# A change to a kernel

A Trainium2 kernel in Tile for eight cores. Each change is traced through the code before it is run; then its result is given, and at the end why.

## The inputs

From the reference program:

~~~python
D_MODEL = 2048
BATCH = 1
SEQ = 256
DEPTH = 1
MIX_WIDTH = D_MODEL
FOURIER_WIDTH = MIX_WIDTH // 2
N_FOURIER_GROUPS = 4
FOURIER_GROUP_DIM = FOURIER_WIDTH // N_FOURIER_GROUPS
ATTN_WIDTH = MIX_WIDTH - FOURIER_WIDTH
HEAD_DIM = 128
N_HEADS = ATTN_WIDTH // HEAD_DIM
WINDOW_DILATIONS = ((128, 1), (512, 4), (2048, 16))
D_FF = 4 * D_MODEL
IN_WIDTH = FOURIER_WIDTH + 3 * ATTN_WIDTH
RMS_EPS = 1e-6
kernel_name = "hybrid_fourier_dilated_alibi_block"
_drawn_inputs = setup_float32
def setup_float32(seed: int = 0) -> dict:
    key = jax.random.key(0)
    ks = jax.random.split(key, 10)
    f32 = jnp.float32
    x = jax.random.normal(ks[0], (BATCH, SEQ, D_MODEL), f32)
    norm_mix_g = 1.0 + 0.02 * jax.random.normal(ks[1], (DEPTH, D_MODEL), f32)
    w_in = jax.random.normal(ks[2], (DEPTH, D_MODEL, IN_WIDTH), f32) * D_MODEL ** -0.5
    w_fourier = jax.random.normal(ks[3], (DEPTH, N_FOURIER_GROUPS, FOURIER_GROUP_DIM, FOURIER_GROUP_DIM), f32) * FOURIER_GROUP_DIM ** -0.5
    w_out = jax.random.normal(ks[4], (DEPTH, MIX_WIDTH, D_MODEL), f32) * MIX_WIDTH ** -0.5
    norm_mlp_g = 1.0 + 0.02 * jax.random.normal(ks[5], (DEPTH, D_MODEL), f32)
    w_up = jax.random.normal(ks[6], (DEPTH, D_MODEL, D_FF), f32) * D_MODEL ** -0.5
    w_down = jax.random.normal(ks[7], (DEPTH, D_FF, D_MODEL), f32) * D_FF ** -0.5
    norm_final_g = 1.0 + 0.02 * jax.random.normal(ks[8], (D_MODEL,), f32)
    return {"x": x, "norm_mix_g": norm_mix_g, "w_in": w_in, "w_fourier": w_fourier,
            "w_out": w_out, "norm_mlp_g": norm_mlp_g, "w_up": w_up, "w_down": w_down,
            "norm_final_g": norm_final_g}
def setup_float32(seed=0):
    import zlib
    import numpy as np
    out = dict(_drawn_inputs(seed))
    spreads = {}
    factors = {'norm_mix_g': 4.899, 'norm_mlp_g': 3.251, 'norm_final_g': 2.863}
    for name, (base, spread) in spreads.items():
        noise = np.random.default_rng([zlib.crc32(name.encode()), seed]).standard_normal(out[name].shape)
        drawn = base * np.exp(spread * noise) if base else spread * noise
        out[name] = __import__('jax').numpy.asarray(drawn.astype(out[name].dtype))
    for name, factor in factors.items():
        out[name] = (out[name] * factor).astype(out[name].dtype)
    return out
def setup_inputs():
    return {k: jnp.asarray(v).astype(jnp.bfloat16) for k, v in setup_float32(0).items()}
~~~

## The kernel

This version passes the check below.

~~~python
import math
from contextlib import ExitStack
import ml_dtypes
import numpy as np
import concourse.bass as bass
from concourse import mybir
from concourse.libnrt import logical_to_physical_core_id, PhysicalAddress
from concourse.replica_groups import get_dma_mask_from_physical
F32 = mybir.dt.float32
BF16 = mybir.dt.bfloat16
ALU = mybir.AluOpType
ACTF = mybir.ActivationFunctionType
AX = mybir.AxisListType
ENG = mybir.EngineType
EPS = 1e-6
SEQ = 256
ACT_SET = 6
GROUPS = [list(range(8))]
def input_shard_spec():
    c8 = ("core_a", "core_b", "hbm")
    cols = ("hbm", "core_a", "core_b")
    return {
        "x": (None, None, "hbm"),
        "norm_mix_g": (None, "hbm"),
        "w_in": (None, "hbm", None),
        "w_fourier": (None, ("core_a", "core_b"), None, "hbm"),
        "w_out": (None, None, cols),
        "norm_mlp_g": (None, cols),
        "w_up": (None, None, c8),
        "w_down": (None, c8, None),
    }
def _tables():
    s = np.arange(SEQ)
    ang = 2.0 * np.pi * ((s[:, None] * s[None, :]) % SEQ) / SEQ
    cs = np.stack([np.cos(ang) / 16.0, np.sin(ang) / 16.0], axis=1)
    cs = cs[:128]
    dist = np.abs(s[:, None] - s[None, :])
    count = (dist <= 64).astype(np.float64) + (dist % 4 == 0) + (dist % 16 == 0)
    bias = np.empty((8, 128, 2, SEQ))
    for h in range(8):
        b = np.where(count > 0, (2.0 ** -(h + 1)) * dist, 1e30)
        bias[h] = b.reshape(2, 128, SEQ).transpose(1, 0, 2)
    count = count.reshape(2, 128, SEQ).transpose(1, 0, 2)
    bf = ml_dtypes.bfloat16
    return (
        np.ascontiguousarray(cs).astype(bf),
        np.ascontiguousarray(bias).astype(bf),
        np.ascontiguousarray(count).astype(np.uint8),
    )
def kernel(tc, ins, outs):
    nc = tc.nc
    with (
        tc.sbuf_pool(name="sb", bufs=1) as sb,
        tc.psum_pool(name="ps", bufs=1) as ps,
    ):
        _body(tc, nc, ins, outs[0], sb, ps)
def _body(tc, nc, ins, out, sb, ps):
    pe, act, dve, pool, sp = nc.tensor, nc.scalar, nc.vector, nc.gpsimd, nc.sync
    def T(shape, name, dtype=BF16):
        return sb.tile(shape, dtype, name=name)
    def P(bank, shape, dtype=F32):
        return ps.tile(shape, dtype, name=f"p{bank}", tag=f"bank{bank}")
    def after(dma, *insts):
        for i in insts:
            tc.add_manual_dep(
                dma.ins,
                i.ins.name,
                mybir.DependencyInfo(mybir.DependencyClass.Sync, mybir.DependencyReason.DATA),
                reason="load pacing",
            )
        return dma
    cs_d, bias_d, cnt_d = (
        nc.inline_tensor(t, name=n) for t, n in zip(_tables(), ("cs_tab", "bias_tab", "cnt_tab"))
    )
    x = T([128, 2, 1024], "x")
    xT = T([128, 8, SEQ], "xT")
    grow = T([32, 128], "grow")
    gT = T([128, 10], "gT", F32)
    ident = T([128, 128], "ident")
    ident32 = T([128, 128], "ident32", F32)
    ones = T([128, 128], "ones")
    ones32 = T([128, 128], "ones32", F32)
    wq, wk, wu_, wv = (T([128, 8, 256], n) for n in ("wq", "wk", "wu_", "wv"))
    bias = T([128, 2, SEQ], "bias")
    cnt = T([128, 2, SEQ], "cnt", mybir.dt.uint8)
    cs = T([128, 2, 2, SEQ], "cs")
    wf = T([128, 2, 128], "wf")
    wo = T([128, 16, 256], "wo")
    wup = T([128, 2, 4, 2, 1024], "wup")
    wdn = T([128, 4, 8, 512], "wdn")
    g3 = T([64, 512], "g3")
    ssp = T([128, 4], "ssp", F32)
    ssall = T([128, 8, 4], "ssall", F32)
    r_q = T([128, SEQ], "r_q", F32)
    r_k = T([128, SEQ], "r_k", F32)
    r_u = T([128, 2, SEQ], "r_u")
    r_v = T([128, 2, 128], "r_v")
    yf_all = T([128, 8, SEQ], "yf_all")
    ya_all = T([128, 8, SEQ], "ya_all")
    hg_all = [T([128, 8, SEQ], f"hg_all{i}") for i in range(2)]
    ss2_all = T([128, 8, 2], "ss2_all", F32)
    hsel = T([128, 2, 2048], "hsel")
    rs = [T([128, 512], f"part{c}") for c in range(4)]
    dn0 = T([128, 2048], "dn0")
    f0 = T([64, 512], "f0")
    FIN = ((0, 256), (256, 512))
    fin = [[T([64, 8, b - a], f"fin{t}{a}") for a, b in FIN] for t in range(2)]
    shared1 = [ssall, r_q, r_k, r_u, r_v, yf_all, ya_all, *hg_all]
    rdy_all = T([128, 8, 2], "rdy_all")
    shared2 = [ss2_all, rdy_all, f0, *rs, *fin[0], *fin[1]]
    NAMES1 = ["ss", "q", "k", "u", "v", "yf0", "yf1", "ya0", "ya1", "h00", "h01", "h1"]
    NAMES2 = ["ss2", "rdy", "half0", "rs0", "rs1", "rs2", "rs30", "rs31", "rs32", "f00", "f01", "f10", "f11", "f12", "f13"]
    S = {}
    def exchanges(names, shared, sources=()):
        S.clear()
        S.update((n, i) for i, n in enumerate(names))
        return tc.collective(
            replica_groups=GROUPS, shared_outs=[t[:] for t in shared],
            shared_ins=[t[:] for t in sources], sems=len(names),
        )
    with tc.manual_schedule(), ExitStack() as stack:
        cc = stack.enter_context(exchanges(NAMES1, shared1))
        def gather(name, dst, src, wait=True):
            inc = cc.remote_dma_broadcast_einops(
                dst, src, remote_sem=cc.sems[S[name]], repeat="R p f -> S p R f"
            )
            if wait:
                cc.wait_inc(cc.sems[S[name]], inc, acquire=[dst])
            return inc
        def a2a(name, dst, src, pattern):
            return cc.remote_dma_broadcast_einops(
                dst, src, remote_sem=cc.sems[S[name]], rearrange=pattern
            )
        chain = []
        def ld(out_, in_, *gates, depth=0):
            i = sp.dma_start(out=out_, in_=in_)
            g = list(gates)
            if depth and len(chain) >= depth:
                g.append(chain[-depth])
            after(i, *g)
            chain.append(i)
            return i
        act.add_instruction(
            mybir.InstLoadActFuncSet(act_func_set_id=ACT_SET, name=nc.get_next_instruction_name())
        )
        xv = ins["x"][0].rearrange("(t p) (h d) -> h p t d", p=128, h=2)
        sp.dma_start(out=x[:, :, 0:512], in_=xv[0])
        act.dma_start(out=x[:, :, 512:1024], in_=xv[1])
        act.dma_start(out=grow[0:8, :], in_=ins["norm_mix_g"].rearrange("o (k p) -> (o k) p", p=128))
        pid_s = sp.partition_id()
        pair_s = sp.snap(pid_s // 2)
        wi = ins["w_in"][0].rearrange("(k p) c -> p k c", p=128)
        wov = ins["w_out"][0].rearrange("(k p) c -> p k c", p=128)
        wupv = ins["w_up"][0].rearrange("(h q c p) f -> p c q h f", h=2, q=4, c=2, p=128)
        wdv = ins["w_down"][0].rearrange("(k p) (c n) -> p c k n", p=128, c=4)
        def load_w(tile, base, *gates, k=slice(0, 8), **kw):
            return ld(tile[:, k, :], wi[:, k, bass.ds(pair_s * 256 + base, 256)], *gates, **kw)
        def load_wo(q, *gates, **kw):
            ld(wo[:, q * 4:q * 4 + 4, :], wov[:, q * 4:q * 4 + 4, :], *gates, **kw)
        def load_up(c, q, h, *gates, **kw):
            ld(wup[:, c, q, h, :], wupv[:, c, q, h, :], *gates, **kw)
        KH = (slice(0, 4), slice(4, 8))
        for kh in KH:
            load_w(wq, 1024, k=kh)
        g3r = T([4, 512], "g3r")
        grow2 = T([2, 128], "grow2")
        sp.dma_start(out=grow2[:], in_=ins["norm_mlp_g"].rearrange("o (k p) -> (o k) p", p=128))
        sp.dma_start(out=g3r[:], in_=ins["norm_final_g"].rearrange("(c f) -> c f", c=4))
        warm = T([128, 512], "warm")
        dve.memset(warm[:], 0.0)
        def fill(bank, n, cols=512):
            p = P(bank, [128, 512])
            for _ in range(n):
                pe.matmul(p[:, 0:cols], lhsT=warm[:, 0:128], rhs=warm[:, 0:cols], start=True, stop=True)
        fill(7, 5)
        pool.memset(ones32[:], 1.0)
        epst = T([128, 1], "epst", F32)
        dve.memset(epst[:], EPS)
        dve.memset(ones[:], 1.0)
        pid_v = dve.partition_id()
        par_v = dve.snap(pid_v % 2)
        oth_v = dve.snap((pid_v + 1) % 2)
        quart_v = dve.snap(pid_v // 2)
        pool.affine_select(
            out=ident32[:], in_=ones32[:], pattern=[[-1, 128]], compare_op=ALU.is_equal,
            fill=0.0, base=0, channel_multiplier=1,
        )
        dve.tensor_copy(ident[:], ident32[:])
        sel = T([128, 68], "sel")
        dve.memset(sel[:], 0.0)
        e16 = T([128, 16], "e16", F32)
        dve.tensor_reduce(e16[:], ident32[:].rearrange("p (r a) -> p a r", a=16), AX.X, ALU.add)
        dve.tensor_copy(sel[:].rearrange("p (a c) -> p a c", c=4)[:, 0:16, 3], e16[:])
        b16 = T([64, 16], "b16", F32)
        dve.tensor_reduce(b16[:], ident32[0:64, 0:64].rearrange("p (a c) -> p a c", c=4), AX.X, ALU.add)
        e4 = T([4, 16, 4], "e4")
        dve.tensor_copy(e4[:], ident[0:4, 0:4].rearrange("p (o c) -> p o c", o=1).to_broadcast([4, 16, 4]))
        gsum = T([64, 16, 4], "gsum", F32)
        dve.tensor_copy(gsum[:], b16[:].rearrange("p (a o) -> p a o", o=1).to_broadcast([64, 16, 4]))
        def inv_sqrt(dst, ssum):
            n = dst.shape[0]
            act.activation(dst[:], ssum[:], ACTF.Ln, scale=1.0 / 2048.0, bias=epst[0:n, :])
            act.activation(dst[:], dst[:], ACTF.Exp, scale=-0.5)
        scr = T([128, 1024], "scr")
        scr2 = T([128, 1024], "scr2")
        def sq_act(t, h):
            act.activation(
                scr[:, 0:512], x[:, t, h * 512:(h + 1) * 512], ACTF.Square,
                accum_out=ssp[:, 2 * h + t:2 * h + t + 1],
            )
        gps = P(6, [128, 16], BF16)
        xps = [P(0, [128, 4, SEQ], BF16), P(1, [128, 2, SEQ], BF16), P(2, [128, 2, SEQ], BF16)]
        xps_k = [xps[0][:, k, :] for k in range(4)] + [xps[1 + k // 2][:, k % 2, :] for k in range(4)]
        def xtrans(k):
            for t in range(2):
                pe.transpose(
                    xps_k[k][:, t * 128:(t + 1) * 128], x[:, t, k * 128:(k + 1) * 128], ident[:]
                )
        def xt_dve(k):
            return dve.tensor_scalar(xT[:, k, :], xps_k[k], gT[:, k:k + 1], None, ALU.mult)
        for k in range(4):
            xtrans(k)
        g_tr = pe.transpose(gps[:, 0:8], grow[0:8, :], ident[0:8, 0:8])
        for k in range(4, 8):
            xtrans(k)
        def sq_dve(t, h):
            return dve.scalar_tensor_tensor(
                scr2[:, 0:512], x[:, t, h * 512:(h + 1) * 512], 1.0, x[:, t, h * 512:(h + 1) * 512],
                ALU.mult, ALU.mult, accum_out=ssp[:, 2 * h + t:2 * h + t + 1],
            )
        for h in range(2):
            sq_act(0, h)
            sq_ev = sq_dve(1, h)
        gather("ss", ssall[:], ssp[:])
        dve.tensor_copy(gT[:, 0:8], gps[:, 0:8])
        for k in range(4):
            xt_dve(k)
        for k in range(4, 8):
            act.activation(xT[:, k, :], xps_k[k], ACTF.Copy, scale=gT[:, k:k + 1])
        load_w(wk, 2048, g_tr, k=KH[0])
        load_w(wk, 2048, k=KH[1])
        for kh in KH:
            load_w(wu_, 0, k=kh, depth=4)
        ld(wf[:], ins["w_fourier"][0, 0].rearrange("(k p) e -> p k e", p=128), depth=4)
        ld(cs[:, 0], cs_d[:], depth=4)
        ld(bias[:], bias_d[bass.ds(pid_s, 1)].rearrange("o p t k -> (o p) t k"), depth=4)
        sst = T([128, 4], "sst", F32)
        dve.tensor_tensor(sst[:], ssall[:, 0, :], ssall[:, 1, :], ALU.add)
        dve.tensor_tensor(sst[:, 0:2], sst[:, 0:2], sst[:, 2:4], ALU.add)
        inv = T([128, 2], "inv", F32)
        inv_sqrt(inv, sst[:, 0:2])
        dinv = T([128, 2, 128], "dinv", F32)
        dve.tensor_scalar(dinv[:, 0, :], ident32[:], inv[:, 0:1], None, ALU.mult)
        act.activation(dinv[:, 1, :], ident32[:], ACTF.Copy, scale=inv[:, 1:2])
        xres = T([128, 2, 256], "xres")
        dve.tensor_copy(xres[:], x[:, :, bass.ds(quart_v * 256, 256)])
        KO = (0, 1, 2, 3, 4, 5, 6, 7)
        def proj_j(p, w, j, ks=KO):
            for k in ks:
                i = pe.matmul(
                    p[:, j, :], lhsT=w[:, k, j * 128:(j + 1) * 128], rhs=xT[:, k, :],
                    start=(k == 0), stop=(k == 7),
                )
            return i
        def send(*items):
            for arm in tc.SwitchCoreId([ENG.Pool], n=128):
                base = arm.logical - arm.logical % 8
                rank = arm.logical % 8
                peer = logical_to_physical_core_id(base + (rank ^ 1))
                pa = PhysicalAddress.from_phys(peer)
                mask = get_dma_mask_from_physical(arm.pa.phys, peer)
                for name, dst, src in items:
                    cc.remote_dma(
                        dst[:], src(1 - rank % 2), remote_sem=cc.sems[S[name]],
                        pid=pa.pnc, routing_id=pa.rid, dma_engine_mask=mask,
                    )
            for name, dst, _ in items:
                cc.wait_inc(cc.sems[S[name]], 16, acquire=[dst[:]])
        q_ps = P(3, [128, 2, SEQ])
        for k in (0, 4, 1, 2, 5, 3, 6, 7):
            for j in range(2):
                pe.matmul(
                    q_ps[:, j, :], lhsT=wq[:, k, j * 128:(j + 1) * 128], rhs=xT[:, k, :],
                    start=(k == 0 and j == 0), stop=(k == 7 and j == 1),
                )
        for sgn in range(2):
            act.activation(
                cs[:, 1].rearrange("p n (k a) -> p n k a", a=2)[:, :, :, sgn],
                cs[:, 0].rearrange("p n (k a) -> p n k a", a=2)[:, :, :, sgn],
                ACTF.Copy, scale=1.0 - 2.0 * sgn,
            )
        k_ps = P(2, [128, 2, SEQ])
        proj_j(k_ps, wk, 0, KO[:4])
        ips = P(6, [128, SEQ])
        pe.matmul(
            ips[:], lhsT=ones32[:], rhs=dinv[:].rearrange("p t c -> p (t c)"), start=True, stop=True
        )
        invb = T([128, 1, SEQ], "invb", F32)
        dve.tensor_copy(invb[:, 0, :], ips[:])
        q_own, q_snd, k_own, k_snd = (T([128, 1, SEQ], n, F32) for n in ("q_own", "q_snd", "k_own", "k_snd"))
        qs = -(128.0 ** -0.5)
        dve.scalar_tensor_tensor(q_snd[:], q_ps[:, bass.ds(oth_v, 1), :], qs, invb[:], ALU.mult, ALU.mult)
        dve.scalar_tensor_tensor(q_own[:], q_ps[:, bass.ds(par_v, 1), :], qs, invb[:], ALU.mult, ALU.mult)
        proj_j(k_ps, wk, 0, KO[4:])
        k_mm = proj_j(k_ps, wk, 1)
        load_w(wv, 3072, k=slice(0, 2), depth=4)
        load_w(wv, 3072, k_mm, k=slice(2, 4))
        k_ev = dve.tensor_tensor(k_snd[:], k_ps[:, bass.ds(oth_v, 1), :], invb[:], ALU.mult)
        dve.tensor_tensor(k_own[:], k_ps[:, bass.ds(par_v, 1), :], invb[:], ALU.mult)
        load_w(wv, 3072, k=KH[1])
        ld(cnt[:], cnt_d[:])
        load_wo(0)
        u_ps = P(4, [128, 2, SEQ])
        um = T([128, 2, SEQ], "um")
        for j in range(2):
            proj_j(u_ps, wu_, j)
        um_ev = act.activation(um[:], u_ps[:], ACTF.Copy)
        load_wo(1, um_ev)
        load_wo(2)
        load_wo(3)
        send(("q", r_q, lambda o: q_snd[:, 0, :]), ("k", r_k, lambda o: k_snd[:, 0, :]))
        qT = T([128, SEQ], "qT", F32)
        kT = T([128, SEQ], "kT", F32)
        dve.tensor_tensor(qT[:], q_own[:, 0, :], r_q[:], ALU.add)
        dve.tensor_tensor(kT[:], k_own[:, 0, :], r_k[:], ALU.add)
        s_ps = [P(t, [128, SEQ]) for t in range(2)]
        def soft_exp(t):
            act.activation(p_[:, t, :], s_sb[:, t, :], ACTF.Exp, scale=-1.0, bias=nm[:, t:t + 1])
        nm = T([128, 2], "nm", F32)
        den = T([128, 2], "den", F32)
        s_sb = T([128, 2, SEQ], "s_sb", F32)
        p_ = T([128, 2, SEQ], "p_")
        pm = T([128, 2, SEQ], "pm")
        pn = T([128, 2, SEQ], "pn")
        for t in range(2):
            pe.matmul(s_ps[t][:], lhsT=qT[:, t * 128:(t + 1) * 128], rhs=kT[:], start=True, stop=True)
            dve.tensor_tensor_reduce(
                s_sb[:, t, :], s_ps[t][:], bias[:, t, :], 1.0, 3.0e38, ALU.add, ALU.min, nm[:, t:t + 1]
            )
            if t == 0:
                soft_exp(t)
        send(("u", r_u, lambda o: um[:]))
        uT = T([128, 2, SEQ], "uT")
        uT_ev = dve.tensor_tensor(uT[:], um[:], r_u[:], ALU.add)
        ab_ps = P(5, [128, 2, 256])
        for m in range(2):
            for n in range(2):
                for k in range(2):
                    pe.matmul(
                        ab_ps[:, m, n * 128:(n + 1) * 128], lhsT=cs[:, k, n, m * 128:(m + 1) * 128],
                        rhs=wf[:, k, :], start=(k == 0), stop=(k == 1),
                    )
        ab = T([128, 2, 256], "ab")
        act.activation(ab[:, :, 0:128], ab_ps[:, :, 0:128], ACTF.Copy)
        act.activation(ab[:, :, 128:256], ab_ps[:, :, 128:256], ACTF.Copy, scale=-1.0)
        soft_exp(1)
        for t in range(2):
            dve.scalar_tensor_tensor(
                pm[:, t, :], p_[:, t, :], 1.0, cnt[:, t, :], ALU.mult, ALU.mult,
                accum_out=den[:, t:t + 1],
            )
            dve.reciprocal(den[:, t:t + 1], den[:, t:t + 1])
            dve.tensor_scalar(pn[:, t, :], pm[:, t, :], den[:, t:t + 1], None, ALU.mult)
        v_snd = T([128, 2, 128], "v_snd")
        v = T([128, 2, 128], "v")
        v_ps = [P(7, [128, 256]), P(3, [128, 256])]
        def values(t):
            for k in range(8):
                pe.matmul(
                    v_ps[t][:], lhsT=xT[:, k, t * 128:(t + 1) * 128], rhs=wv[:, k, :],
                    start=(k == 0), stop=(k == 7),
                )
            return dve.tensor_scalar(
                v_snd[:, t, :], v_ps[t][:, bass.ds(oth_v * 128, 128)], inv[:, t:t + 1], None, ALU.mult
            )
        load_up(0, 0, 0, uT_ev)
        values(0)
        pq_ps = P(2, [128, 2, 256])
        pq = T([128, 2, 256], "pq")
        for t in range(2):
            for m in range(2):
                pe.matmul(
                    pq_ps[:, t, :], lhsT=uT[:, m, t * 128:(t + 1) * 128], rhs=ab[:, m, :],
                    start=(m == 0), stop=(m == 1),
                )
        for t in range(2):
            act.activation(pq[:, t, :], pq_ps[:, t, :], ACTF.Copy, scale=inv[:, t:t + 1])
        values(1)
        send(("v", r_v, lambda o: v_snd[:]))
        TOK = (slice(0, 128), slice(128, 256))
        yf_ps = P(0, [128, SEQ])
        for t in range(2):
            for n in range(2):
                i = pe.matmul(
                    yf_ps[:], lhsT=pq[:, t, n * 128:(n + 1) * 128], rhs=cs[:, t, n, :],
                    start=(t == 0 and n == 0), stop=(t == 1 and n == 1),
                )
                yf_mm = i if t + n == 0 else yf_mm
        ld(wup[:, 0, 0, 1, 0:512], wupv[:, 0, 0, 1, 0:512], yf_mm)
        yf = T([128, SEQ], "yf")
        act.activation(yf[:], yf_ps[:], ACTF.Copy)
        for t in range(2):
            gather(f"yf{t}", yf_all[:, :, TOK[t]], yf[:, TOK[t]])
        pt_ps = [P(1, [128, 2, 128], BF16), P(2, [128, 2, 128], BF16)]
        o_ps = [P(0, [128, 128]), P(2, [128, 128])]
        pT = [T([128, 2, 128], f"pT{t}") for t in range(2)]
        ya = T([128, SEQ], "ya")
        for t in range(2):
            for kt in range(2):
                pe.transpose(pt_ps[t][:, kt, :], pn[:, t, kt * 128:(kt + 1) * 128], ident[:])
        dve.tensor_copy(pT[0][:], pt_ps[0][:])
        act.activation(pT[1][:], pt_ps[1][:], ACTF.Copy)
        for t in range(2):
            dve.scalar_tensor_tensor(
                v[:, t, :], v_ps[t][:, bass.ds(par_v * 128, 128)], inv[:, t:t + 1], r_v[:, t, :],
                ALU.mult, ALU.add,
            )
        h_ps = [[P(4, [128, 128])[:], P(5, [128, 128])[:]]]
        h1 = P(6, [128, SEQ])
        h_ps.append([h1[:, TOK[0]], h1[:, TOK[1]]])
        for c in range(2):
            for t in range(2):
                pe.matmul(
                    h_ps[c][t], lhsT=xres[:, t, c * 128:(c + 1) * 128], rhs=ident[:],
                    start=(c == 0 or t == 0), stop=False,
                )
        for t in range(2):
            for kt in range(2):
                pe.matmul(o_ps[t][:], lhsT=v[:, kt, :], rhs=pT[t][:, kt, :], start=(kt == 0), stop=(kt == 1))
            ya_ev = dve.tensor_copy(ya[:, TOK[t]], o_ps[t][:])
            gather(f"ya{t}", ya_all[:, :, TOK[t]], ya[:, TOK[t]])
        g2_ps = P(1, [128, 2], BF16)
        pe.transpose(g2_ps[:], grow2[:], ident[0:2, 0:2])
        dve.tensor_copy(gT[:, 8:10], g2_ps[:])
        g3_ps = P(7, [64, 512])
        pe.matmul(g3_ps[:], lhsT=e4[:].rearrange("p a c -> p (a c)"), rhs=g3r[:], start=True, stop=True)
        act.activation(g3[:], g3_ps[:], ACTF.Copy)
        ld(wup[:, 0, 0, 1, 512:1024], wupv[:, 0, 0, 1, 512:1024], ya_ev)
        load_up(0, 1, 0)
        def wo_part(out_, c, part, cols=slice(0, SEQ), last=False):
            src = ya_all if part else yf_all
            for r in range(8):
                pe.matmul(
                    out_, lhsT=wo[:, part * 8 + r, c * 128:(c + 1) * 128], rhs=src[:, r, cols],
                    start=False, stop=(last and r == 7),
                )
        hg = [T([128, SEQ], f"hg{c}") for c in range(2)]
        hb = [T([128, SEQ], f"hb{c}") for c in range(2)]
        hsq = [T([128, SEQ], f"hsq{c}") for c in range(2)]
        def h0_out(t):
            wo_part(h_ps[0][t], 0, 1, TOK[t], True)
            ev = dve.tensor_scalar(hg[0][:, TOK[t]], h_ps[0][t], gT[:, 8:9], None, ALU.mult)
            gather(f"h0{t}", hg_all[0][:, :, TOK[t]], hg[0][:, TOK[t]])
            act.activation(hsq[0][:, TOK[t]], h_ps[0][t], ACTF.Square)
            act.activation(hb[0][:, TOK[t]], h_ps[0][t], ACTF.Copy)
            return ev
        wo_part(h_ps[0][0], 0, 0, TOK[0])
        wo_part(h_ps[1][0], 1, 0, TOK[0])
        wo_part(h_ps[0][1], 0, 0, TOK[1])
        h0_out(0)
        hg0_ev = h0_out(1)
        load_up(0, 1, 1, hg0_ev)
        load_up(0, 2, 0)
        load_up(0, 2, 1)
        wo_part(h_ps[1][1], 1, 0, TOK[1])
        wo_part(h1[:], 1, 1, last=True)
        hg_ev = dve.tensor_scalar(hg[1][:], h1[:], gT[:, 9:10], None, ALU.mult)
        gather("h1", hg_all[1][:], hg[1][:])
        act.activation(hsq[1][:], h1[:], ACTF.Square)
        act.activation(hb[1][:], h1[:], ACTF.Copy)
        stack.close()
        cc = stack.enter_context(exchanges(NAMES2, shared2, [dn0]))
        a_ps = [P(b, [128, 2, SEQ]) for b in (0, 1, 2, 3)]
        aT = T([128, 8, SEQ], "aT")
        def up(c, q, h, f, cols=slice(0, SEQ), start=False):
            pe.matmul(
                a_ps[f // 2][:, f % 2, cols], lhsT=wup[:, c, q, h, f * 128:(f + 1) * 128],
                rhs=hg_all[c][:, q * 2 + h, cols], start=start and f % 2 == 0,
                stop=(c == 1 and q == 3 and h == 1 and f % 2 == 1),
            )
        for t in range(2):
            for h in range(2):
                for f in range(8):
                    up(0, 0, h, f, TOK[t], t == 0 and h == 0)
        load_up(0, 3, 0, hg_ev)
        for c in range(2):
            for q in range(3 - 3 * c, 4):
                for h in range(2):
                    if (c, q, h) != (0, 3, 0):
                        load_up(c, q, h, depth=5)
        for c in range(4):
            for hh in range(2):
                ld(wdn[:, c, hh * 4:hh * 4 + 4, :], wdv[:, c, hh * 4:hh * 4 + 4, :], depth=3)
        for q in range(1, 4):
            for h in range(2):
                for f in range(8):
                    up(0, q, h, f)
        ht_ps = P(7, [128, 2, SEQ], BF16)
        for t in range(2):
            for c in range(2):
                pe.transpose(
                    ht_ps[:, t, c * 128:(c + 1) * 128], hb[c][:, t * 128:(t + 1) * 128], ident[:]
                )
        for t in range(2):
            dve.memset(hsel[:, t, :], 0.0)
        dve.tensor_copy(hsel[:, :, bass.ds(par_v * 1024 + quart_v * 256, 256)], ht_ps[:])
        s2_ps = P(4, [128, 2])
        for t in range(2):
            for c in range(2):
                pe.matmul(
                    s2_ps[:, t:t + 1], lhsT=hsq[c][:, t * 128:(t + 1) * 128], rhs=ones[:, 0:1],
                    start=(c == 0), stop=(c == 1),
                )
        s2 = T([128, 2], "s2", F32)
        act.activation(s2[:], s2_ps[:], ACTF.Copy)
        gather("ss2", ss2_all[:], s2[:])
        for q in range(2):
            for h in range(2):
                for f in range(8):
                    up(1, q, h, f)
        arb = [T([128, 2, SEQ], f"ar{i}", F32) for i in range(2)]
        for p2 in range(4):
            for q in range(2, 4):
                for h in range(2):
                    for f in (2 * p2, 2 * p2 + 1):
                        up(1, q, h, f)
            ap = a_ps[p2][:]
            ar = arb[p2 % 2]
            act.activation(ar[:], ap, ACTF.Relu)
            dve.tensor_tensor(aT[:, 2 * p2:2 * p2 + 2, :], ap, ar[:], ALU.mult)
        sc2 = T([128, 2], "sc2", F32)
        dve.tensor_reduce(sc2[:], ss2_all[:].rearrange("p r t -> p t r"), AX.X, ALU.add)
        dve.tensor_scalar(sc2[:], sc2[:], 1.0 / 2048.0, EPS, ALU.mult, ALU.add)
        rs2 = T([128, 2], "rs2", F32)
        dve.reciprocal(rs2[:], sc2[:])
        banks = [4, 5, 6, 7]
        def down(p, t, c, ks, cols=slice(0, 512)):
            for k in ks:
                pe.matmul(
                    p[:], lhsT=aT[:, k, t * 128:(t + 1) * 128], rhs=wdn[:, c, k, cols],
                    start=(k == 0), stop=(k == 7),
                )
        def down_out(p, t, c, name=None, cols=slice(0, 512)):
            a, b = cols.start, cols.stop
            d = dn0[:, c * 512 + a:c * 512 + b] if t == 0 else T([128, b - a], f"dn{c}{a}")[:]
            i = dve.scalar_tensor_tensor(
                d, p[:], rs2[:, t:t + 1], hsel[:, t, c * 512 + a:c * 512 + b], ALU.mult, ALU.add
            )
            if t == 1:
                inc = a2a(name, rs[c][:, cols], d, "R (S a) f -> S (R a) f")
                cc.wait_inc(cc.sems[S[name]], inc, acquire=[rs[c][:, cols]])
            return i
        BASE = (0, 384, 512)
        f_ps = [P(1, [64, 384]), P(2, [64, 128])]
        def fin_add(c, banks_=(0, 1)):
            for bk in banks_:
                pe.matmul(
                    f_ps[bk][:], lhsT=sel[:, 3 - c:67 - c], rhs=rs[c][:, BASE[bk]:BASE[bk + 1]],
                    start=(c == 0), stop=(c == 3),
                )
        fss_t = [T([64, 2], f"fss{t}", F32) for t in range(2)]
        fg = s_sb[0:64].rearrange("p t k -> p (t k)")
        fsq = T([64, 512], "fsq")
        fg0 = T([64, 512], "fg0")
        def fin_square(t, bk):
            a, b = (0, 512) if t == 0 else BASE[bk:bk + 2]
            f = f0[:] if t == 0 else f_ps[bk][:]
            act.activation(fsq[:, a:b], f, ACTF.Square, accum_out=fss_t[t][:, bk:bk + 1])
            dve.tensor_tensor((fg, fg0)[t == 0][:, a:b], f, g3[:, a:b], ALU.mult)
        def fin_norm(t):
            g_ps = P(3, [64, 1])
            n = t + 1
            for h in range(n):
                pe.matmul(
                    g_ps[:], lhsT=gsum[:].rearrange("p a c -> p (a c)"), rhs=fss_t[t][:, h:h + 1],
                    start=(h == 0), stop=(h == n - 1),
                )
            fi = T([64, 1], f"fi{t}", F32)
            inv_sqrt(fi, g_ps)
            return fi
        def fin_out(t, fi):
            for i, (a, b) in enumerate(FIN):
                fo = T([64, b - a], f"fo{t}{a}")
                if t == 0 and i == 0:
                    dve.tensor_scalar(fo[:], fg0[:, a:b], fi[:, 0:1], None, ALU.mult)
                    gather("f00", fin[0][i][:], fo[:])
                elif t == 0:
                    act.activation(fo[:], fg0[:, a:b], ACTF.Copy, scale=fi[:, 0:1])
                else:
                    dve.tensor_scalar(fo[:], fg[:, a:b], fi[:, 0:1], None, ALU.mult)
                    for j in range(2):
                        r = slice(j * 32, j * 32 + 32)
                        gather(f"f1{2 * i + j}", fin[1][i][r], fo[r])
            return fo
        def fin_store(eng, t, i, r0=0, r1=64):
            a, b = FIN[i]
            return eng.dma_start(
                out=out[0, t * 128:(t + 1) * 128, :].rearrange(
                    "(r a) (c f) -> (a c) r f", a=16, c=4
                )[r0:r1, :, a:b],
                in_=fin[t][i][r0:r1],
            )
        n_down = [0]
        def down_bank():
            n_down[0] += 1
            return banks[(n_down[0] - 1) % 4]
        for c in range(3):
            p = P(down_bank(), [128, 512])
            down(p, 0, c, range(8))
            down_out(p, 0, c)
        p10 = P(down_bank(), [128, 512])
        down(p10, 1, 0, range(2))
        p = P(down_bank(), [128, 512])
        down(p, 0, 3, range(8))
        down_out(p, 0, 3)
        inc = gather("rdy", rdy_all[:], dn0[:, 2046:2048], wait=False)
        cc.wait_inc(cc.sems[S["rdy"]], inc, acquire=[rdy_all[:]], block_collective=True)
        inc = cc.remote_dma_broadcast_einops(
            f0[:], dn0[:], remote_sem=cc.sems[S["half0"]], reduce="R (S a) (c f) -> S (a c) f",
            op=ALU.add, sizes={"f": 512},
        )
        cc.wait_inc(cc.sems[S["half0"]], inc, acquire=[f0[:]], acquire_for_writing=[dn0[:]])
        down(p10, 1, 0, range(2, 8))
        down_out(p10, 1, 0, "rs0")
        for c in range(1, 3):
            p = P(down_bank(), [128, 512])
            down(p, 1, c, range(8))
            down_out(p, 1, c, f"rs{c}")
            if c == 1:
                fin_square(0, 0)
        for i, (a, b) in enumerate(((0, 256), (256, 384), (384, 512))):
            p = P(down_bank(), [128, b - a])
            down(p, 1, 3, range(4 if i == 0 else 8), slice(a, b))
            if i == 0:
                fo01 = fin_out(0, fin_norm(0))
                down(p, 1, 3, range(4, 8), slice(a, b))
            down_out(p, 1, 3, f"rs3{i}", slice(a, b))
        gather("f01", fin[0][1][:], fo01[:])
        fin_store(sp, 0, 0)
        fin_store(sp, 0, 1)
        for bk in range(2):
            for c in range(4):
                fin_add(c, (bk,))
            fin_square(1, bk)
        fin_out(1, fin_norm(1))
        for j in range(4):
            fin_store(act if j % 2 else sp, 1, j // 2, j % 2 * 32, j % 2 * 32 + 32)
~~~

## The check

Each version is built for the chip and then run in the instruction-level simulator with its race detector on. The run must end, and the outputs must be finite and agree with the reference within bounds. A version can fail by a data race, a semaphore race, a deadlock, NaN or inf, wrong values, a read of memory that it has not written, or a refusal by the build. The simulator fills memory that was never written with NaN and refuses most reads of bytes that still belong to an earlier tile. Tile gives a tile its slot at its first write; tiles of one tag take their slots in the order in which the code first writes them, while other ready work may be reordered; a deadlock over slots is found when the kernel is built. The race detector takes semaphore waits and drains, with what follows from them, as order. Queue order serves between TensorE's matmuls and transposes, except in the row-tile case below; on another engine it does not order a compute instruction's write after an earlier compute instruction's read, whatever the distance. It also counts as data races, when nothing orders them, two engines on one PSUM bank and 32-partition quadrant, reads included; two matmuls from different row tiles of one tiling mode into one bank and quadrant; and two Pool instructions in which different Q7 cores both read or both write the same 16 partitions, the cores being counted from each operand's start partition. A wait on an engine's compute instruction covers its earlier compute instructions. Most reads of SBUF or PSUM bytes last written under another tensor's name are refused, padding included.

## Change 1, to the kernel above

~~~diff
--- before.py
+++ after.py
@@ -106,10 +106,10 @@
     FIN = ((0, 256), (256, 512))
     fin = [[T([64, 8, b - a], f"fin{t}{a}") for a, b in FIN] for t in range(2)]
     shared1 = [ssall, r_q, r_k, r_u, r_v, yf_all, ya_all, *hg_all]
-    rdy_all = T([128, 8, 2], "rdy_all")
-    shared2 = [ss2_all, rdy_all, f0, *rs, *fin[0], *fin[1]]
+    rdy_all = [T([128, 8, 2], f"rdy_all{i}") for i in range(2)]
+    shared2 = [ss2_all, *rdy_all, f0, *rs, *fin[0], *fin[1]]
     NAMES1 = ["ss", "q", "k", "u", "v", "yf0", "yf1", "ya0", "ya1", "h00", "h01", "h1"]
-    NAMES2 = ["ss2", "rdy", "half0", "rs0", "rs1", "rs2", "rs30", "rs31", "rs32", "f00", "f01", "f10", "f11", "f12", "f13"]
+    NAMES2 = ["ss2", "rdya", "rdyb", "half0a", "half0b", "rs0", "rs1", "rs2", "rs30", "rs31", "rs32", "f00", "f01", "f10", "f11", "f12", "f13"]
     S = {}
     def exchanges(names, shared, sources=()):
         S.clear()
@@ -604,38 +604,48 @@
         def down_bank():
             n_down[0] += 1
             return banks[(n_down[0] - 1) % 4]
-        for c in range(3):
+        def half0(n, c0, c1):
+            rdy = rdy_all["ab".index(n)]
+            inc = gather("rdy" + n, rdy[:], dn0[:, c1 * 512 - 2:c1 * 512], wait=False)
+            cc.wait_inc(cc.sems[S["rdy" + n]], inc, acquire=[rdy[:]], block_collective=True)
+            f = f0[:].rearrange("(a c) f -> a c f", c=4)[:, c0:c1, :]
+            inc = cc.remote_dma_broadcast_einops(
+                f, dn0[:, c0 * 512:c1 * 512], remote_sem=cc.sems[S["half0" + n]],
+                reduce="R (S a) (c f) -> S a c f", op=ALU.add, sizes={"f": 512, "a": 16},
+            )
+            cc.wait_inc(
+                cc.sems[S["half0" + n]], inc, acquire=[f],
+                acquire_for_writing=[dn0[:, c0 * 512:c1 * 512]],
+            )
+        def down_t0(c):
             p = P(down_bank(), [128, 512])
             down(p, 0, c, range(8))
             down_out(p, 0, c)
+        down_t0(0)
+        down_t0(1)
         p10 = P(down_bank(), [128, 512])
-        down(p10, 1, 0, range(2))
-        p = P(down_bank(), [128, 512])
-        down(p, 0, 3, range(8))
-        down_out(p, 0, 3)
-        inc = gather("rdy", rdy_all[:], dn0[:, 2046:2048], wait=False)
-        cc.wait_inc(cc.sems[S["rdy"]], inc, acquire=[rdy_all[:]], block_collective=True)
-        inc = cc.remote_dma_broadcast_einops(
-            f0[:], dn0[:], remote_sem=cc.sems[S["half0"]], reduce="R (S a) (c f) -> S (a c) f",
-            op=ALU.add, sizes={"f": 512},
-        )
-        cc.wait_inc(cc.sems[S["half0"]], inc, acquire=[f0[:]], acquire_for_writing=[dn0[:]])
-        down(p10, 1, 0, range(2, 8))
+        down(p10, 1, 0, range(4))
+        down_t0(2)
+        half0("a", 0, 3)
+        down(p10, 1, 0, range(4, 5))
+        down_t0(3)
+        half0("b", 3, 4)
+        down(p10, 1, 0, range(5, 8))
         down_out(p10, 1, 0, "rs0")
         for c in range(1, 3):
             p = P(down_bank(), [128, 512])
-            down(p, 1, c, range(8))
-            down_out(p, 1, c, f"rs{c}")
+            down(p, 1, c, range(8 if c == 1 else 5))
             if c == 1:
                 fin_square(0, 0)
+            else:
+                fo01 = fin_out(0, fin_norm(0))
+                down(p, 1, c, range(5, 8))
+            down_out(p, 1, c, f"rs{c}")
+        gather("f01", fin[0][1][:], fo01[:])
         for i, (a, b) in enumerate(((0, 256), (256, 384), (384, 512))):
             p = P(down_bank(), [128, b - a])
-            down(p, 1, 3, range(4 if i == 0 else 8), slice(a, b))
-            if i == 0:
-                fo01 = fin_out(0, fin_norm(0))
-                down(p, 1, 3, range(4, 8), slice(a, b))
+            down(p, 1, 3, range(8), slice(a, b))
             down_out(p, 1, 3, f"rs3{i}", slice(a, b))
-        gather("f01", fin[0][1][:], fo01[:])
         fin_store(sp, 0, 0)
         fin_store(sp, 0, 1)
         for bk in range(2):
~~~

### Trace

1. The hunks in order.
 - Tiles: `rdy_all` becomes two tiles `[128, 8, 2]`, both in `shared2`.
 - `NAMES2`: `rdy` becomes `rdya`/`rdyb` and `half0` becomes `half0a`/`half0b`, so 15 semaphores become 17.
 - `half0(n, c0, c1)`: a ready gather, a reducing exchange and their waits, over columns `c0*512:c1*512` of `dn0` and a strided partition view of `f0`.
 - `down_t0`: the old loop body. The order becomes t0 chunks 0 and 1, then `p10` k 0–3, chunk 2, `half0("a",0,3)`, `p10` k 4, chunk 3, `half0("b",3,4)`, `p10` k 5–7.
 - Tail: `fin_norm(0)` and `fin_out(0)` move from chunk 3 into t=1 chunk 2, split at k=5. The `f01` gather moves ahead of the chunk 3 loop.

2. Names and indices. `exchanges` rebuilds `S` from `NAMES2` and takes `sems=len(names)`, which is 17. The helper looks up `"rdy" + n` and `"half0" + n`, giving `rdya`, `half0a`, `rdyb`, `half0b`; all four are listed. No remaining line uses `S["rdy"]` or `S["half0"]`. `"ab".index(n)` is 0 then 1, so each gather has its own tile and its own semaphore. The new tile adds 32 bytes per partition before padding, so a space sum is not needed.

3. Does the ready gather stand for all the columns that peers then read? For `a`, its source is `dn0[:, 1534:1536]`, the last two columns of chunk 2. The writer is `down_out(p, 0, 2)` on VectorE, with `d = dn0[:, 1024:1536]`. Chunks 0 and 1 were written by earlier VectorE instructions, and a wait on an engine's compute instruction covers its earlier compute instructions. So `rdya` from a core implies that its columns 0:1536 are complete. For `b`, the source is `dn0[:, 2046:2048]`, from chunk 3, and the exchange reads 1536:2048. Both exchanges follow a `wait_inc` with `block_collective=True`, so neither can start before all cores have reported. This order closes.

4. Can chunk 3's write disturb the first exchange? `down_t0(3)` writes `dn0[:, 1536:2048]`; exchange `a` reads `dn0[:, 0:1536]` on each core. The bytes are disjoint. No later line writes `dn0`, since `down_out` with `t == 1` allocates a fresh `dn{c}{a}` tile. The `acquire_for_writing` ranges 0:1536 and 1536:2048 together cover the old whole-tile range.

5. Shapes of the exchanges. Source `a` per core is [128, 1536]. With eight cores in S and `a`=16, `(S a)` is 128; with `f`=512, `c` is 3. The result for one S is [16, 3, 512]. The destination is `f0` viewed as [16, 4, 512] and cut to `[:, 0:3, :]`, also [16, 3, 512]. For `b` both sides are [16, 1, 512]. Element (a, c) goes to partition 4a+c, the same place as the old `(a c)`. Partitions 4a+0..2 come from `a` and 4a+3 from `b`; all 64 rows are written once, with no overlap.

6. Is that destination legal? Its partition walk is step 4 count 16, then step 1 count 3: a non-leading dimension steps whole partitions. The Trainium skill's DMA page warns that such an SBUF-side pattern builds and runs but is mis-addressed on the chip, because later steps stay inside the row of dim 0; a destination walked through a shape register is exempt. The printed lines do not show how `remote_dma_broadcast_einops` splits this pattern into transfers, so whether one transfer carries both partition dimensions cannot be settled. For `b` the middle count is 1 and the doubt does not arise. If one transfer did carry both, rows 4a+1 and 4a+2 would be wrong or unwritten. This stays an open risk.

7. Who reads `f0` first? `fin_square(0, 0)`, placed in t=1 chunk 1: ScalarE squares `f0[:]` and VectorE multiplies it by `g3`. Both waits, `acquire=[f]` for `a` and for `b`, come earlier in the code and together cover 64 rows. A read after only one of them would need the wait for `b` to be missing; it is present.

8. PSUM banks. `down_bank` yields 4, 5, 6, 7 in a cycle. Chunk 0 takes 4, chunk 1 takes 5, `p10` takes 6, chunk 2 takes 7, chunk 3 takes 4. Then t=1 chunk 1 takes 5, chunk 2 takes 6, and the three pieces of chunk 3 take 7, 4 and 5. Bank 6 is reused by t=1 chunk 2 after `down_out(p10, 1, 0, "rs0")`, which is written earlier. Bank 4 for t0 chunk 3 needs t0 chunk 0 evacuated, which is also earlier. The previous holders, such as `h1` in 6 and `ht_ps` in 7, have had their last readers by then. No slot cycle appears.

9. Accumulation flags. `p10` runs k 0–3, 4, 5–7: start at k=0, stop at k=7, each k once. Between the pieces come matmuls into banks 7 and 4, not 6. By the skill's PSUM page a starting matmul clears only the bits of its own bank, so the partial sum survives. For t=1 chunk 2, k 0–4 run in bank 6, then the `fin_norm(0)` matmul starts bank 3, then k 5–7 resume. Bank 3's earlier `a_ps` holder was read by ScalarE and VectorE before `down` could use `aT`.

10. Could the moved `fin_norm(0)` lock the cores? TensorE waits there for `fss_t[0]`, which needs `f0`, which needs `rdya` and `rdyb` from every core and both exchanges. Those depend only on t0 chunks 0–3, all issued before this point, and on nothing after it. VectorE's `fin_out` scaling waits for `fi` and stands before chunk 2's `down_out`; `fi` needs only k 0–4 and the bank 3 matmul to issue. Every core runs the same order of exchanges. No cycle forms.

11. The moved `f01` gather. Its source `fo01` is returned by `fin_out(0, ...)`, whose second piece is written by ScalarE, and the assignment occurs when `c == 2`, before the gather. The destination `fin[0][1]` is in `shared2` and is read only by `fin_store(sp, 0, 1)`, further down, after the gather's wait. The semaphore `f01` is used once.

12. Weighing. Ordering, semaphores, banks, shapes and values all close. The riskiest new access is exchange `a`'s write into partitions 4a+c of `f0`: its coverage and its two acquires close the read side, while the multi-dimension partition walk is left to unseen lowering. No printed line shows a certain failure, so the forecast is a pass, with wrong values or a refused pattern as the remaining danger.

Verdict before the run: it passes the check (chance of passing: 75 in 100).

### Result

The version was refused by the build.

~~~text
AssertionError: an SBUF operand that walks partition rows in a dim other than its first is built with AP.rearrange_multi_partition, not passed as a plain AP: AP(tensor=Tile(name='f0_137', shape=VecI64([128, 512]), dtype=dt.bfloat16, base_partition=0, manual_sbuf_range=None, manual_base_name=None, donated_from=None), offset=0, ap=[[2048, 16], [512, 3], [1, 512]], const_val=None, runtime_checks=(), dep_tracking_offset=None)
~~~

## Trying a fix

Step 6 found this pattern: the refused `ap=[[2048, 16], [512, 3], [1, 512]]` on `f0` is its step 4 count 16, then step 1 count 3, walk. A repair must give each exchange one partition dimension; pulling chunk by chunk keeps row 4a+c.

~~~diff
--- before.py
+++ after.py
@@ -110,5 +110,5 @@
     shared2 = [ss2_all, *rdy_all, f0, *rs, *fin[0], *fin[1]]
     NAMES1 = ["ss", "q", "k", "u", "v", "yf0", "yf1", "ya0", "ya1", "h00", "h01", "h1"]
-    NAMES2 = ["ss2", "rdya", "rdyb", "half0a", "half0b", "rs0", "rs1", "rs2", "rs30", "rs31", "rs32", "f00", "f01", "f10", "f11", "f12", "f13"]
+    NAMES2 = ["ss2", "rdya", "rdyb", "half00", "half01", "half02", "half03", "rs0", "rs1", "rs2", "rs30", "rs31", "rs32", "f00", "f01", "f10", "f11", "f12", "f13"]
     S = {}
     def exchanges(names, shared, sources=()):
@@ -609,13 +609,14 @@
             inc = gather("rdy" + n, rdy[:], dn0[:, c1 * 512 - 2:c1 * 512], wait=False)
             cc.wait_inc(cc.sems[S["rdy" + n]], inc, acquire=[rdy[:]], block_collective=True)
-            f = f0[:].rearrange("(a c) f -> a c f", c=4)[:, c0:c1, :]
-            inc = cc.remote_dma_broadcast_einops(
-                f, dn0[:, c0 * 512:c1 * 512], remote_sem=cc.sems[S["half0" + n]],
-                reduce="R (S a) (c f) -> S a c f", op=ALU.add, sizes={"f": 512, "a": 16},
-            )
-            cc.wait_inc(
-                cc.sems[S["half0" + n]], inc, acquire=[f],
-                acquire_for_writing=[dn0[:, c0 * 512:c1 * 512]],
-            )
+            for c in range(c0, c1):
+                f = f0[:].rearrange("(a c) f -> a c f", c=4)[:, c, :]
+                src = dn0[:, c * 512:(c + 1) * 512]
+                inc = cc.remote_dma_broadcast_einops(
+                    f, src, remote_sem=cc.sems[S[f"half0{c}"]],
+                    reduce="R (S a) f -> S a f", op=ALU.add,
+                )
+                cc.wait_inc(
+                    cc.sems[S[f"half0{c}"]], inc, acquire=[f], acquire_for_writing=[src],
+                )
         def down_t0(c):
             p = P(down_bank(), [128, 512])
~~~

Each destination becomes `[[2048, 16], [1, 512]]`, with partitions walked only in the first dimension, so the refused shape is gone. Four chunks still fill all 64 rows, each on its own semaphore, making 19 in `NAMES2`. The remaining risks are a limit on that count, a rule against a partition step of four rows in a reducing exchange, and a race that the refusal hid. They are moderate, so a pass is more likely than not. Chance of passing: 66 in 100.

The patched version passed the check.

The pass confirms that four pulls, each stepping partitions in dim 0 alone, are accepted and give right values in the simulator; it was not run on a chip. The patch cures the fault for the check. What it gives up is the single three-chunk exchange `a`, now three pulls with their own semaphores and waits. "A repair must give each exchange one partition dimension" is too strong: the message also offers `AP.rearrange_multi_partition`. That route was not tested.

## Why change 1 failed

The rule comes from the message: an SBUF operand that walks partition rows outside its first dim is not accepted as a plain AP. The Trainium skill's DMA page holds the matching rule, that the partition comes from dim 0 alone. Before the change the call passed `f0[:]` whole and left the `(a c)` grouping to the `reduce=` string, so its operand had one partition step.

On a chip. The build refuses this version, so no program exists and nothing reaches a chip.

The trace in hindsight. Step 6 is the step that went wrong. It wrote out the exact walk and cited the right DMA warning, then left the matter open because the printed lines "do not show how `remote_dma_broadcast_einops` splits this pattern". The operand is formed in the kernel by the `rearrange` and slice, before any splitting, and it already steps rows in its second dim; the kernel before the change gave the same call the plain `f0[:]`. That contrast, with the rule on the DMA page, was reason enough to forecast a failure, though the page speaks of a pattern that builds and mis-addresses, so it pointed to wrong values and not to a refusal by the build.

Step 12 then ranked this as only a "remaining danger", although it named "a refused pattern".

Step 5's counts and placement are right, and the patched version keeps the placement, but they say nothing of whether the operand is legal; that was left to step 6.

Step 3's conclusion stands: the blocking wait holds each core's pulls, which under `reduce=` read the peers' `dn0`, until all cores have reported.

To carry over. When a change splits the partition axis of an SBUF operand with `rearrange`, write out the step and count pairs of the result. If it is passed as a plain AP, check that only dim 0 steps whole rows, before asking how the callee would lower it; the message names `AP.rearrange_multi_partition` for an operand that has to walk rows in a later dim.
